# A change to a kernel

A Trainium2 kernel in Tile. Each change is traced through the code before it is run; then its result is given, and at the end why.

## The inputs

From the reference program:

~~~python
D_MODEL = 2048
BATCH = 1
SEQ = 512
DEPTH = 2
HEAD_DIM = 128
N_HEADS_NA = 6
N_HEADS_DIL = 6
N_HEADS_MEM = 4
W_NA = N_HEADS_NA * HEAD_DIM
W_DIL = N_HEADS_DIL * HEAD_DIM
W_MEM = N_HEADS_MEM * HEAD_DIM
MIX_WIDTH = W_NA + W_DIL + W_MEM
IN_SPLITS = (W_NA,) * 4 + (W_DIL,) * 4 + (W_MEM,) * 2
IN_COLS = sum(IN_SPLITS)
N_MEM = 256
GRID_W = 64
NA_WIN_ROWS = 8
NA_WIN_COLS = 16
NA_QCOL_BLOCK = 16
NA_KCOL_BLOCK = 32
DIL_CONFIGS = ((128, 1), (512, 4), (2048, 16))
ROPE_THETA = 10000.0
EPS = 1e-6
NEG = -1e30
SCALE = HEAD_DIM ** -0.5
kernel_name = "hybrid_natten_dilated_memory_encoder"
_drawn_inputs = setup_inputs
def setup_inputs(seed: int = 0) -> dict:
    key = jax.random.key(seed)
    ks = jax.random.split(key, 10)
    f32 = jnp.float32
    x = jax.random.normal(ks[0], (BATCH, SEQ, D_MODEL), f32)
    mem = jax.random.normal(ks[1], (BATCH, N_MEM, D_MODEL), f32)
    norm_g = 1.0 + 0.02 * jax.random.normal(ks[2], (DEPTH, D_MODEL), f32)
    w_in = jax.random.normal(ks[3], (DEPTH, D_MODEL, IN_COLS), f32) * D_MODEL ** -0.5
    na_rpb = 0.02 * jax.random.normal(ks[4], (DEPTH, N_HEADS_NA, 2 * NA_WIN_ROWS - 1, 2 * NA_WIN_COLS - 1), f32)
    mem_norm_g = 1.0 + 0.02 * jax.random.normal(ks[5], (D_MODEL,), f32)
    w_mem_kv = jax.random.normal(ks[6], (DEPTH, D_MODEL, 2 * W_MEM), f32) * D_MODEL ** -0.5
    w_out = jax.random.normal(ks[7], (DEPTH, MIX_WIDTH, D_MODEL), f32) * MIX_WIDTH ** -0.5
    final_g = 1.0 + 0.02 * jax.random.normal(ks[8], (D_MODEL,), f32)
    return {"x": x, "mem": mem, "norm_g": norm_g, "w_in": w_in, "na_rpb": na_rpb,
            "mem_norm_g": mem_norm_g, "w_mem_kv": w_mem_kv, "w_out": w_out, "final_g": final_g}
def setup_inputs(seed=0):
    import zlib
    import numpy as np
    out = dict(_drawn_inputs(seed))
    spreads = {}
    factors = {'norm_g': 8.0, 'na_rpb': 8.0, 'mem_norm_g': 8.0, 'final_g': 2.864}
    for name, (base, spread) in spreads.items():
        noise = np.random.default_rng([zlib.crc32(name.encode()), seed]).standard_normal(out[name].shape)
        drawn = base * np.exp(spread * noise) if base else spread * noise
        out[name] = __import__('jax').numpy.asarray(drawn.astype(out[name].dtype))
    for name, factor in factors.items():
        out[name] = (out[name] * factor).astype(out[name].dtype)
    return out
~~~

## The kernel

This version passes the check below.

~~~python
import math
from contextlib import ExitStack
import concourse.bass as bass
import concourse.tile as tile
from concourse import mybir
from concourse.masks import make_identity
from concourse._compat import with_exitstack
F32 = mybir.dt.float32
F32R = mybir.dt.float32r
I32 = mybir.dt.int32
BF16 = mybir.dt.bfloat16
AF = mybir.ActivationFunctionType
ALU = mybir.AluOpType
AX = mybir.AxisListType
PSUM = bass.MemoryType.PSUM
DRAM = bass.MemoryType.DRAM
P = 128
T = 512
D = 2048
KO = D // P
NL = 2
H_NA, H_DL, H_M = 6, 6, 4
NMEM = 256
SCALE = P ** -0.5
EPS = 1e-6
NEG = -1e30
ROWS = 8
W_HALF = 1024
W_BUFS = 4
AHEAD = 3
U_BUFS = 66
QK_PAIRS = 3
PAIRS = 4
TWO = {(s, h): QK_PAIRS for s, n in (("naq", 6), ("dlq", 6)) for h in range(n)}
TWO |= {("g", j): QK_PAIRS if j == 0 else PAIRS for j in range(0, 14, 2)}
PLAIN = 2
LAST = 2
WARM = 13
NA_TIMES = (7.0, 1.2, 3.0)
DIL_TIMES = (11.0, 1.3, 4.0)
MEM_TIMES = (4.0, 0.7, 3.5)
FIRST_LOADS = (0, 3, 2, 2, 2, 2, 2, 2)
SEQ = (
    [("v", 0)]
    + [("mv", 0)]
    + [("mk", h) for h in range(H_M)]
    + [("mq", h) for h in range(H_M)]
    + [(s, h) for h in range(4) for s in ("naq", "nak")]
    + [("v", 1)]
    + [(s, h) for h in range(4, 6) for s in ("naq", "nak")]
    + [(s, h) for h in range(2) for s in ("dlq", "dlk")]
    + [("v", 2)]
    + [(s, h) for h in range(2, 6) for s in ("dlq", "dlk")]
    + [("g", j) for j in range(16)]
    + [("o", j) for j in range(16)]
)
WPOS = {}
for _key in SEQ:
    WPOS[_key] = sum(4 if s in ("v", "mv") else 1 for s, _ in SEQ[:len(WPOS)])
MIX = [("m", h) for h in range(H_M)] + [("na", h) for h in range(H_NA)] + [("dl", h) for h in range(H_DL)]
NA_KB = [(0, 2), (0, 3), (1, 4), (2, 4)]
NA_COL = [0, 8, 24, 32]
NA_WIN = [128, 64, 64, 0]
NA_MASK = [0, 1, 1, 2]
NA_W = 256
@with_exitstack
def hybrid_kernel(ctx: ExitStack, tc: tile.TileContext, xT, memT, gains, rpbw, wts, cs_tab, dil_tab, na_tab, outT):
    nc = tc.nc
    cpool = ctx.enter_context(tc.tile_pool(name="cpool", bufs=1))
    sb = ctx.enter_context(tc.tile_pool(name="sb", bufs=2))
    ps = ctx.enter_context(tc.tile_pool(name="ps", bufs=1, space=PSUM))
    dpool = ctx.enter_context(tc.tile_pool(name="dpool", bufs=1, space=DRAM))
    uid = [0]
    def nm(s):
        uid[0] += 1
        return f"{s}_{uid[0]}"
    def f32t(tag, bufs, n=T):
        return sb.tile([P, n], F32, tag=tag, bufs=bufs, name=nm(tag))
    def f32rt(tag, bufs, n=T):
        return sb.tile([P, n], F32R, tag=tag, bufs=bufs, name=nm(tag))
    def u32():
        return f32t("u", U_BUFS)
    def u32r():
        return f32rt("u", U_BUFS)
    def tmp(n=T):
        return sb.tile([P, T], F32, tag="tmp", bufs=4, name=nm("tmp"))[:, :n]
    def x_tile(n):
        tag = ("p", "p", "p", "p", "pth", "pth", "ptl", "ptl")[n % 8]
        return f32t(tag, 4 if tag == "p" else 2)
    def acc_bank():
        return ps.tile([P, T], F32, tag="acc", bufs=4, name=nm("acc"))
    def sc_bank():
        return ps.tile([P, T], F32, tag="sc", bufs=3, name=nm("sc"))
    def stat():
        return sb.tile([P, 1], F32, tag="stat", bufs=24, name=nm("stat"))
    ones = cpool.tile([P, P], F32, tag="ones", name="ones")
    nc.gpsimd.memset(ones, 1.0)
    warm = cpool.tile([P, 1], F32, tag="warm", name="warm")
    eps = cpool.tile([P, 1], F32, tag="eps", name="eps")
    nc.gpsimd.memset(eps, EPS)
    x0 = x_tile(0)
    nc.scalar.dma_start(out=x0, in_=xT[0])
    g_sb = cpool.tile([P, 4 * KO], F32, tag="g_sb", name="g_sb")
    nc.scalar.dma_start(out=g_sb, in_=gains)
    ident = cpool.tile([P, P], F32, tag="ident", name="ident")
    make_identity(nc, ident)
    nc.scalar.activation(warm, ones[:, 0:1], AF.Exp)
    dil_sb = cpool.tile([P, 7 * P], F32, tag="dil_sb", name="dil_sb")
    rstd = cpool.tile([P, T], F32, tag="rstd", name="rstd")
    rstd_tok = cpool.tile([P, 4], F32, tag="rstd_tok", name="rstd_tok")
    rstd_m = cpool.tile([P, NMEM], F32, tag="rstd_m", name="rstd_m")
    rstd_mtok = cpool.tile([P, 2], F32, tag="rstd_mtok", name="rstd_mtok")
    ssq = cpool.tile([P, T], F32, tag="ssq", name="ssq")
    bank = sc_bank()
    for _ in range(WARM):
        nc.tensor.matmul(bank[:, :P], lhsT=ones, rhs=ones, start=True, stop=True)
    xs = dpool.tile([KO, P, T], F32, tag="xs", name="xs")
    ys = dpool.tile([KO, P, T], F32, tag="ys", name="ys")
    stream = []
    for layer in range(NL):
        at = 0
        twos = dict(TWO)
        twos.update({("o", j): PAIRS for j in range(PLAIN, KO if layer + 1 < NL else KO - LAST, 2)})
        second = False
        for key in SEQ:
            tiles = 4 if key[0] in ("v", "mv") else 1
            if second:
                second = False
            elif key in twos:
                two = {"at": at, "ns": twos[key]}
                stream += [(layer, key, part) for part in (
                    (at, 1), ("a", two), (at + 1, 1), ("b", two), ("s2 s4", two), ("s1 s3", two))]
                second = True
            else:
                stream += [(layer, key, (at + i // 2, i % 2)) for i in range(2 * tiles)]
            at += tiles
    ready = []
    used = [0]
    def load_half(layer, at, half, pieces, between):
        raw, hi, lo = f32t("wr", W_BUFS, W_HALF), f32rt("wh", W_BUFS, W_HALF), f32rt("wl", W_BUFS, W_HALF)
        n = W_HALF // pieces
        for c in range(0, W_HALF, n):
            nc.sync.dma_start(out=raw[:, c:c + n], in_=wts[layer, at, :, half * W_HALF + c:half * W_HALF + c + n])
            if c == 0:
                between()
            split(raw[:, c:c + n], hi[:, c:c + n], lo[:, c:c + n])
        return hi, lo
    def next_half(layer, key):
        n = used[0]
        assert stream[n][:2] == (layer, key)
        while len(ready) < min(n + 1 + AHEAD, len(stream)):
            m = len(ready)
            if isinstance(stream[m][2][0], str):
                ready.append(combine(stream[m][0], *stream[m][2]))
                continue
            def load_xs():
                for _ in range(FIRST_LOADS[m] if m < len(FIRST_LOADS) else 0):
                    load_x()
            if m > 0:
                load_xs()
            ready.append(load_half(stream[m][0], *stream[m][2], 2 if m == 0 else 1,
                                   load_xs if m == 0 else lambda: None))
        used[0] += 1
        w, ready[n] = ready[n], None
        return w
    def combine(layer, part, two):
        hi, lo = f32rt("wh", W_BUFS, W_HALF), f32rt("wl", W_BUFS, W_HALF)
        c = two["ns"] * P
        if part == "a":
            for i, name in enumerate("ab"):
                two[name] = f32t("wr", W_BUFS, W_HALF)
                nc.sync.dma_start(out=two[name], in_=wts[layer, two["at"] + i, :, :W_HALF])
            return split(two["a"], hi, lo)
        a, b = two["a"], two["b"]
        if part == "b":
            split(b[:, c:], hi[:, c:], lo[:, c:])
            a1, a2, b1, b2 = a[:, :c], a[:, T:T + c], b[:, :c], b[:, T:T + c]
            for out, x, y in ((b2, b1, b2), (b1, b1, a1), (a1, a1, b2), (a2, a2, a1)):
                nc.vector.tensor_tensor(out, x, y, ALU.add)
            return hi, lo
        w = a if part == "s2 s4" else b
        split(*(x.rearrange("p (h c) -> p h c", h=2)[:, :, :c] for x in (w, hi, lo)))
        return hi, lo
    def split(x, hi, lo):
        nc.scalar.copy(hi, x)
        nc.vector.tensor_tensor(lo, x, hi.bitcast(F32), ALU.subtract)
        return hi, lo
    def split_scaled(x, g, hi, lo):
        nc.scalar.activation(hi, x, AF.Copy, scale=g)
        nc.vector.scalar_tensor_tensor(lo, x, g, hi.bitcast(F32), ALU.mult, ALU.subtract)
        return hi, lo
    clock = [0.0]
    steps = []
    def pump():
        while steps and steps[0][0] <= clock[0]:
            steps.pop(0)[1]()
    def flush():
        while steps:
            steps.pop(0)[1]()
    def mm3(out, a, b, start, stop, parts=((0, 0), (0, 1), (1, 0)), shared=False):
        for n, (i, j) in enumerate(parts):
            nc.tensor.matmul(out, lhsT=a[i], rhs=b[j], start=start and n == 0, stop=stop and n == 2,
                             skip_group_check=shared)
        clock[0] += 3 * out.shape[-1] / 2400.0
    def gemm_t(l, key, act, n=T, beside=None):
        acc = acc_bank()
        for half in range(2):
            hi, lo = next_half(l, key)
            for k8 in range(8):
                if beside is not None and k8 % 4 == 0:
                    beside()
                ko = half * 8 + k8
                sl = slice(k8 * P, (k8 + 1) * P)
                mm3(acc[:, :n], (hi[:, sl], lo[:, sl]), act[ko], ko == 0, ko == KO - 1)
                pump()
        return acc
    def gemm_two(l, key, act, mixed, ns, take, tile2=lambda: f32t("pth", 2)):
        first, second, part = acc_bank(), acc_bank(), sc_bank()
        n = T // 2
        left, right = slice(0, n), slice(n, T)
        def plain(acc, w, k8s, kos, start=False):
            for k8, ko in zip(k8s, kos):
                sl = slice(k8 * P, (k8 + 1) * P)
                mm3(acc, (w[0][:, sl], w[1][:, sl]), act[ko], start and k8 == 0, False)
                pump()
        def product(out, w, c0, b, start=False, stop=False, shared=False):
            for i in range(ns):
                sl = slice(c0 + i * P, c0 + (i + 1) * P)
                mm3(out, (w[0][:, sl], w[1][:, sl]), b(i), start and i == 0, stop and i == ns - 1, shared=shared)
                pump()
        def half_of(k, ts):
            return lambda i: (act[k + i][0][:, ts], act[k + i][1][:, ts])
        def mixed_of(c):
            return lambda i: (mixed[i][c // 2][0][:, c % 2 * n:(c % 2 + 1) * n],
                              mixed[i][c // 2][1][:, c % 2 * n:(c % 2 + 1) * n])
        others = [k for k in range(8) if k % 4 >= ns]
        plain(first, next_half(l, key), range(8), range(8, KO), True)
        w = next_half(l, key)
        e1, e2, u2 = tile2(), tile2(), tmp(n)
        product(part[:, left], w, 0, half_of(0, left), start=True, stop=True, shared=True)
        nc.scalar.copy(e1[:, left], part[:, left])
        product(first[:, left], w, T, half_of(4, left))
        plain(first, w, others, others)
        plain(second, next_half(l, key), range(8), range(8, KO), True)
        w = next_half(l, key)
        plain(second, w, others, others)
        product(second[:, left], w, T, mixed_of(2), stop=True)
        w = next_half(l, key)
        product(part[:, left], w, 0, mixed_of(1), stop=True, shared=True)
        nc.scalar.copy(u2, part[:, left])
        product(first[:, right], w, T, half_of(4, right), stop=True)
        w = next_half(l, key)
        product(part[:, right], w, T, mixed_of(0), stop=True, shared=True)
        nc.vector.tensor_tensor(e1[:, right], part[:, right], u2, ALU.add)
        product(part[:, left], w, 0, mixed_of(3), stop=True, shared=True)
        nc.scalar.copy(e2[:, left], part[:, left])
        nc.vector.tensor_tensor(e1, first, e1, ALU.add)
        take(0, e1)
        nc.vector.tensor_tensor(e2[:, right], part[:, right], e2[:, left], ALU.add)
        nc.vector.tensor_tensor(e2, second, e2, ALU.subtract)
        take(1, e2)
    def seldom(work):
        turns = iter(range(100))
        return lambda: work() if next(turns) % 2 else None
    def whole(x):
        y = tmp()
        nc.vector.tensor_tensor(y, x[0].bitcast(F32), x[1].bitcast(F32), ALU.add)
        return y
    def mix_pair(y, z, tile2=lambda: f32t("p", 4)):
        n = T // 2
        c, d = tile2(), tile2()
        nc.vector.tensor_tensor(c[:, :n], y[:, :n], y[:, n:], ALU.subtract)
        nc.vector.scalar_tensor_tensor(c[:, n:], c[:, :n], -1.0, z[:, n:], ALU.mult, ALU.subtract)
        nc.vector.tensor_tensor(d[:, n:], z[:, n:], y[:, n:], ALU.subtract)
        nc.vector.tensor_tensor(d[:, :n], z[:, :n], c[:, n:], ALU.add)
        return split(c, u32r(), u32r()), split(d, u32r(), u32r())
    def gemm_v(l, key, act, ntok, hook=None, ko_first=False):
        accs = [acc_bank() for _ in range(ntok)]
        for q in range(8):
            hi, lo = next_half(l, key)
            if hook is not None:
                hook(q)
            if hook is not None and q == 0 and ko_first:
                for kk in range(2):
                    ts = [slice(t * P, (t + 1) * P) for t in range(ntok)]
                    sl = slice(kk * 512, (kk + 1) * 512)
                    for i, j in ((0, 0), (0, 1), (1, 0)):
                        w = (hi, lo)[j][:, sl]
                        for t in range(ntok):
                            nc.tensor.matmul(accs[t], lhsT=act[kk][i][:, ts[t]], rhs=w,
                                             start=kk + i + j == 0, stop=False)
                clock[0] += 6 * ntok * 512 / 2400.0
                continue
            for t in range(ntok):
                ts = slice(t * P, (t + 1) * P)
                for kk in range(2):
                    ko = 2 * q + kk
                    sl = slice(kk * 512, (kk + 1) * 512)
                    mm3(accs[t], (act[ko][0][:, ts], act[ko][1][:, ts]), (hi[:, sl], lo[:, sl]),
                        ko == 0, ko == KO - 1)
                    pump()
        return accs
    def add_square(src, first, n=T, acc=None):
        acc = ssq if acc is None else acc
        if first:
            nc.scalar.activation(acc[:, :n], src, AF.Square)
        else:
            sq = tmp(n)
            nc.scalar.activation(sq, src, AF.Square)
            eng = nc.vector if acc is ssq else nc.gpsimd
            eng.tensor_tensor(acc[:, :n], acc[:, :n], sq, ALU.add)
    def rsqrt(out, src_ps, n):
        a = sb.tile([P, 4], F32, tag="rs", bufs=4, name=nm("rs"))[:, :n]
        nc.vector.tensor_scalar(a, src_ps, 1.0 / D, EPS, ALU.mult, ALU.add)
        u = sb.tile([P, 4], F32, tag="rs", bufs=4, name=nm("rs"))[:, :n]
        nc.vector.tensor_scalar(out.bitcast(I32), a.bitcast(I32), -0.5, 1597463007.0, ALU.mult, ALU.add)
        for _ in range(3):
            nc.vector.tensor_tensor(u, out, out, ALU.mult)
            nc.vector.scalar_tensor_tensor(u, u, -0.5, a, ALU.mult, ALU.mult)
            nc.vector.scalar_tensor_tensor(out, u, 1.5, out, ALU.add, ALU.mult)
    def rms_sums(tok, n, *accs):
        nt = n // P
        pt = sc_bank()
        for t in range(nt):
            for i, acc in enumerate(accs):
                nc.tensor.matmul(pt[:, t:t + 1], lhsT=acc[:, t * P:(t + 1) * P], rhs=ones[:, 0:1],
                                 start=i == 0, stop=i == len(accs) - 1)
        rsqrt(tok, pt[:, :nt], nt)
        dg = tmp()
        for t in range(nt):
            c = slice(t * P, (t + 1) * P)
            nc.vector.tensor_scalar(dg[:, c], ident, tok[:, t:t + 1], None, ALU.mult)
        return dg
    def rms_rows(bc, dg, n):
        pb = sc_bank()
        for t in range(n // P):
            c = slice(t * P, (t + 1) * P)
            nc.tensor.matmul(pb[:, c], lhsT=ones, rhs=dg[:, c], start=True, stop=True)
        if bc is not None:
            nc.scalar.copy(bc, pb[:, :n])
        return pb
    def attend(name, q, score, v, order, first, gap, wait):
        out, probs, pts, bank = [], {}, {}, []
        def scores(qt):
            probs[qt] = score(qt)
        def transposes(n):
            tr = sc_bank()
            qs = order[n][1]
            w = len(qs) * P
            for i, (qt, col) in enumerate(qs):
                nc.tensor.transpose(tr[:, i * P:(i + 1) * P], probs[qt][:, col:col + P], ident)
            clock[0] += len(qs) * 0.107
            pts[n] = split(tr[:, :w], f32rt("pth", 2)[:, :w], f32rt("ptl", 2)[:, :w])
        def values(n):
            kt, qs = order[n]
            if n == 0:
                out.append(u32())
                bank.append(ps.tile([P, T], F32, tag="pv", bufs=1, name=nm("pv")))
            c0 = qs[0][0] * P
            mm3(bank[0][:, c0:c0 + len(qs) * P], v[kt], pts.pop(n), n == 0, n == len(order) - 1,
                ((0, 0), (1, 0), (0, 1)))
            if n == len(order) - 1:
                nc.scalar.copy(out[0], bank[0])
                nc.scalar.dma_start(out=ys[MIX.index(name)], in_=out[0])
        at = clock[0] + first
        for qt in range(4):
            steps.append((at, lambda qt=qt: scores(qt)))
            at += gap
        at += wait
        for n in range(len(order) + 1):
            if n < len(order):
                steps.append((at, lambda n=n: transposes(n)))
            if n > 0:
                steps.append((at, lambda n=n - 1: values(n)))
            at += 2 * gap
        steps.sort(key=lambda s: s[0])
    def softmax(s, neg_max, scale, src):
        l = stat()
        nc.scalar.activation(s, src, AF.Exp, bias=neg_max, scale=scale, accum_out=l)
        r = stat()
        nc.vector.reciprocal(r, l)
        nc.vector.tensor_scalar(s, s, r, None, ALU.mult)
    def biased_scores(q, k, qt, k0, w, bias, s):
        sc = sc_bank()
        qs = slice(qt * P, (qt + 1) * P)
        mm3(sc[:, :w], (q[0][:, qs], q[1][:, qs]), (k[0][:, k0:k0 + w], k[1][:, k0:k0 + w]), True, True)
        neg_max = stat()
        nc.vector.tensor_tensor_reduce(out=s, in0=sc[:, :w], in1=bias, scale=-1.0, scalar=3e38,
                                       op0=ALU.add, op1=ALU.min, accum_out=neg_max)
        softmax(s, neg_max, -1.0, s)
    def na_head(l, h, q, k, v, namask):
        e = sb.tile([P, 384], F32, tag="e", bufs=2, name=nm("e"))
        nc.sync.dma_start(out=e, in_=rpbw[l, h])
        nab = sb.tile([P, 3 * NA_W], F32, tag="nab", bufs=1, name=nm("nab"))
        def score(cb):
            m = slice(NA_MASK[cb] * NA_W, (NA_MASK[cb] + 1) * NA_W)
            if cb != 2:
                nc.gpsimd.tensor_tensor(nab[:, m], e[:, NA_WIN[cb]:NA_WIN[cb] + NA_W], namask[NA_MASK[cb]],
                                        ALU.add)
            s = f32t("p", 4)
            k0 = NA_COL[cb] * ROWS
            at = k0 - NA_KB[cb][0] * P
            if at:
                nc.gpsimd.memset(s[:, :at], 0.0)
                nc.gpsimd.memset(s[:, at + NA_W:at + NA_W + at], 0.0)
            biased_scores(q, k, cb, k0, NA_W, nab[:, m], s[:, at:at + NA_W])
            return s
        order = []
        for kt in (0, 3, 1, 2):
            order.append((kt, [(cb, (kt - NA_KB[cb][0]) * P) for cb in range(4) if NA_KB[cb][0] <= kt < NA_KB[cb][1]]))
        attend(("na", h), q, score, v, order, *NA_TIMES)
    def dil_head(h, q, k, v):
        def score(qt):
            s = f32t("p", 4)
            biased_scores(q, k, qt, 0, T, dil_sb[:, (3 - qt) * P:(7 - qt) * P], s)
            return s
        attend(("dl", h), q, score, v, [(kt, [(qt, kt * P) for qt in range(4)]) for kt in range(4)], *DIL_TIMES)
    def mem_head(h, q, mk, v):
        def score(qt):
            sc = sc_bank()
            qs = slice(qt * P, (qt + 1) * P)
            mm3(sc[:, :NMEM], (q[0][:, qs], q[1][:, qs]), mk, True, True)
            neg_max = stat()
            nc.vector.tensor_reduce(neg_max, sc[:, :NMEM], AX.X, ALU.max, negate=True)
            s = f32t("p", 4)
            softmax(s[:, :NMEM], neg_max, 1.0, sc[:, :NMEM])
            return s
        attend(("m", h), q, score, v, [(kt, [(qt, kt * P) for qt in range(4)]) for kt in range(2)], *MEM_TIMES)
    def act_tile(l, ko, x):
        return split_scaled(x, g_sb[:, l * KO + ko:l * KO + ko + 1], u32r(), u32r())
    xraw = [x0]
    diag = []
    squared = [0]
    def load_x():
        x = x_tile(len(xraw))
        nc.sync.dma_start(out=x, in_=xT[len(xraw)])
        xraw.append(x)
    act = []
    def next_act(l):
        ko = len(act)
        x = x_tile(ko)
        nc.sync.dma_start(out=x, in_=xs[ko])
        act.append(act_tile(l, ko, x))
    for l in range(NL):
        mem = []
        macc = sb.tile([P, NMEM], F32, tag="e", bufs=2, name=nm("macc")) if l == 0 else None
        def memory_tile():
            raw = u32()
            k2 = len(mem) // 2
            nc.sync.dma_start(out=raw.rearrange("p (k n) -> p k n", k=2),
                              in_=memT[2 * k2:2 * k2 + 2].rearrange("k p n -> p k n"))
            hi, lo = u32r(), u32r()
            for i in range(2):
                ko, c = 2 * k2 + i, slice(i * NMEM, (i + 1) * NMEM)
                mem.append(split_scaled(raw[:, c], g_sb[:, 2 * KO + ko:2 * KO + ko + 1], hi[:, c], lo[:, c]))
                if l == 0:
                    add_square(raw[:, c], ko == 0, NMEM, macc)
        def beside_first(q):
            if l > 0:
                while len(act) < min(2 * q + 6, KO):
                    next_act(l)
            else:
                tiles = range(len(act), min(2 * q + 4, KO))
                for ko in tiles:
                    act.append(act_tile(0, ko, xraw[ko]))
                while squared[0] < (0, 2, 5, 8, 11, 14, 16, 16)[q]:
                    add_square(xraw[squared[0]], squared[0] == 0)
                    squared[0] += 1
            if q >= 4:
                memory_tile()
            at = 6 if l == 0 else 3
            if q == at:
                diag.append(rms_sums(rstd_tok, T, ssq))
            if q == at + 1:
                rms_rows(rstd, diag.pop(), T)
        def beside_mv(q):
            if q < 4:
                memory_tile()
        def scaled(x, scale, out):
            nc.vector.scalar_tensor_tensor(out, x, scale, rstd, ALU.mult, ALU.mult)
            return split(out, u32r(), u32r())
        def turned(x, scale):
            u = tmp()
            nc.vector.scalar_tensor_tensor(u[64:], x[:64], scale, rope_s[:64], ALU.mult, ALU.mult)
            nc.vector.scalar_tensor_tensor(u[:64], x[64:], scale, rope_s[64:], ALU.mult, ALU.mult)
            nc.vector.scalar_tensor_tensor(x, x, scale, rope_c, ALU.mult, ALU.mult)
            nc.vector.tensor_tensor(x, x, u, ALU.add)
            return split(x, u32r(), u32r())
        def qk_tiles(key, rotate):
            out = []
            def take(i, x):
                scale = (SCALE, 1.0)[i]
                out.append(turned(x, scale) if rotate else scaled(x, scale, x))
            gemm_two(l, key, act, mixed, QK_PAIRS, take, u32)
            return out
        mixed = []
        def mix_acts():
            i = len(mixed)
            if i < QK_PAIRS:
                mixed.append(mix_pair(whole(act[i]), whole(act[4 + i]), u32))
        def v_split(accs, scales):
            out = []
            for t, acc in enumerate(accs):
                out.append(split_scaled(acc, scales[:, t:t + 1], u32r(), u32r()))
            return out
        def head_v(v, i):
            return [(hi[:, i * P:(i + 1) * P], lo[:, i * P:(i + 1) * P]) for hi, lo in v]
        def memory_heads():
            accs = gemm_v(l, ("mv", 0), mem, 2, beside_mv)
            mk = []
            for h in range(H_M):
                if h % 2 == 0:
                    hi, lo = u32r(), u32r()
                t = tmp(NMEM)
                c = slice((h % 2) * NMEM, (h % 2 + 1) * NMEM)
                if h == 0 and l == 0:
                    diag.append(rms_sums(rstd_mtok, NMEM, macc))
                acc = gemm_t(l, ("mk", h), mem, NMEM)
                if h == 0:
                    if l == 0:
                        rms_rows(rstd_m, diag.pop(), NMEM)
                    mv = v_split(accs, rstd_mtok)
                nc.vector.tensor_tensor(t, acc[:, :NMEM], rstd_m, ALU.mult)
                mk.append(split(t, hi[:, c], lo[:, c]))
            for h in range(H_M):
                q = scaled(gemm_t(l, ("mq", h), act, beside=seldom(mix_acts)), SCALE, tmp())
                mem_head(h, q, mk[h], head_v(mv, h))
        for n in range(H_NA + H_DL):
            if n % 4 == 0:
                v = v_split(gemm_v(l, ("v", n // 4), act, 4, beside_first if n == 0 else None,
                                   n == 0 and l == 0), rstd_tok)
            if n == 0:
                memory_heads()
                masks = [u32(), u32()]
                nc.sync.dma_start(out=masks[0], in_=na_tab[:, :T])
                nc.sync.dma_start(out=masks[1][:, :NA_W], in_=na_tab[:, T:])
                namask = [masks[0][:, :NA_W], masks[0][:, NA_W:], masks[1][:, :NA_W]]
            if n == H_NA - 1:
                if l == 0:
                    nc.sync.dma_start(out=dil_sb, in_=dil_tab)
                rope_c, rope_s = u32(), u32()
                for table, rows in ((rope_c, cs_tab[0]), (rope_s, cs_tab[1])):
                    nc.sync.dma_start(out=table, in_=rows)
                    nc.gpsimd.tensor_tensor(table, table, rstd, ALU.mult)
            if n < H_NA:
                na_head(l, n, *qk_tiles(("naq", n), False), head_v(v, n % 4), namask)
            else:
                dil_head(n - H_NA, *qk_tiles(("dlq", n - H_NA), True), head_v(v, n % 4))
        gated = []
        def head():
            y = u32()
            nc.sync.dma_start(out=y, in_=ys[len(gated)])
            gated.append(y)
            return y
        def gate(z, y):
            e = tmp()
            nc.vector.tensor_tensor(e, z, rstd, ALU.mult)
            nc.scalar.activation(e, e, AF.Silu)
            nc.vector.tensor_tensor(y, y, e, ALU.mult)
        for j in range(KO):
            if ("g", j) in TWO:
                y = [head(), head()]
                gemm_two(l, ("g", j), act, mixed, TWO["g", j], lambda i, z: gate(z, y[i]), u32)
                if j == 0:
                    for i in range(QK_PAIRS, PAIRS):
                        mixed.append(mix_pair(whole(act[i]), whole(act[4 + i])))
            elif ("g", j - 1) not in TWO:
                y = head()
                gate(gemm_t(l, ("g", j), act), y)
        assert not steps
        mix = [split(y, u32r(), u32r()) for y in gated]
        act = []
        out = []
        mixed = []
        def load_old(j):
            old = f32t("p", 4)
            nc.sync.dma_start(out=old, in_=xT[j] if l == 0 else xs[j])
            return old
        def new_x(j, x):
            add_square(x, j == 0)
            if l + 1 < NL:
                nc.sync.dma_start(out=xs[j], in_=x)
            else:
                nc.scalar.activation(x, x, AF.Copy, scale=g_sb[:, 3 * KO + j:3 * KO + j + 1])
                out.append(x)
        for j in range(PLAIN):
            old = load_old(j)
            acc = gemm_t(l, ("o", j), mix)
            x = u32()
            nc.vector.tensor_tensor(x, acc, old, ALU.add)
            new_x(j, x)
            for i in range(j * PAIRS // PLAIN, (j + 1) * PAIRS // PLAIN):
                mixed.append(mix_pair(gated[i], gated[PAIRS + i]))
        end = KO if l + 1 < NL else KO - LAST
        for j in range(PLAIN, end, 2):
            olds = [load_old(j), load_old(j + 1)]
            def take(i, e):
                x = u32()
                nc.vector.tensor_tensor(x, e, olds[i], ALU.add)
                new_x(j + i, x)
            gemm_two(l, ("o", j), mix, mixed, PAIRS, take)
            if l + 1 < NL and j == end - 4:
                for _ in range(4):
                    next_act(l + 1)
        mixed = None
    cols = range(KO - LAST, KO)
    olds, ws = {}, {}
    for j in cols:
        olds[j] = u32()
        nc.sync.dma_start(out=olds[j], in_=xs[j])
        out.append(u32())
    n = T // 2
    spans = [slice(0, n), slice(n, T)]
    squares = [[ssq[:, ts]] for ts in spans]
    def project(half, j, between=None):
        ts = spans[half]
        acc = acc_bank()
        if j not in ws:
            ws[j] = [next_half(NL - 1, ("o", j)) for _ in range(2)]
        for ko in range(KO):
            w, sl = ws[j][ko // 8], slice(ko % 8 * P, (ko % 8 + 1) * P)
            mm3(acc[:, :n], (w[0][:, sl], w[1][:, sl]), (mix[ko][0][:, ts], mix[ko][1][:, ts]), ko == 0, ko == KO - 1)
            if between is not None and ko == 5:
                between()
        x = out[j][:, ts]
        nc.vector.tensor_tensor(x, acc[:, :n], olds[j][:, ts], ALU.add)
        sq = tmp(n)
        nc.scalar.activation(sq, x, AF.Square)
        squares[half].append(sq)
        nc.scalar.activation(x, x, AF.Copy, scale=g_sb[:, 3 * KO + j:3 * KO + j + 1])
    nc.scalar.activation(warm, out[KO - LAST - 1][:, 0:1], AF.Abs_reciprocal_sqrt)
    def scales(half):
        pb = sc_bank()[:, :n]
        for i, sq in enumerate(squares[half]):
            nc.tensor.matmul(pb, lhsT=ones, rhs=sq, start=i == 0, stop=i == LAST)
        r, a, u = tmp(n), f32t("p", 4)[:, :n], f32t("p", 4)[:, :n]
        nc.scalar.activation(r, pb, AF.Abs_reciprocal_sqrt, bias=eps, scale=1.0 / D)
        nc.vector.tensor_scalar(a, pb, 1.0 / D, EPS, ALU.mult, ALU.add)
        nc.vector.tensor_tensor(u, r, r, ALU.mult)
        nc.vector.scalar_tensor_tensor(u, u, -0.5, a, ALU.mult, ALU.mult)
        nc.vector.scalar_tensor_tensor(r, u, 1.5, r, ALU.add, ALU.mult)
        return r
    def finish(half, bc):
        ts = spans[half]
        j0 = 0
        for k in (1, 3, 4, 4, 4):
            y = f32t("wr", W_BUFS, W_HALF).rearrange("p (j n) -> p j n", j=4)
            for j in range(k):
                nc.vector.tensor_tensor(y[:, j], out[j0 + j][:, ts], bc, ALU.mult)
            nc.sync.dma_start(out=outT[j0:j0 + k, :, ts].rearrange("j p n -> p j n"), in_=y[:, :k])
            j0 += k
    for j in cols:
        project(0, j)
    for j in cols:
        project(1, j, (lambda: finish(0, scales(0))) if j == cols[0] else None)
    finish(1, scales(1))
GRID_W, CB = 64, 16
def _tables(np):
    tok = np.arange(T).reshape(ROWS, GRID_W).T.reshape(T)
    half = P // 2
    inv = np.power(np.float32(10000.0), -np.arange(half, dtype=np.float32) / np.float32(half)).astype(np.float32)
    ang = tok.astype(np.float32)[None, :] * inv[:, None]
    cos, sin = np.cos(ang).astype(np.float32), np.sin(ang).astype(np.float32)
    cs = np.stack([np.concatenate([cos, cos]), np.concatenate([sin, -sin])])
    c, r = np.divmod(np.arange(P), ROWS)
    dlt = ((r[None, None] - r[:, None, None]) * GRID_W + (np.arange(7)[None, :, None] - 3) * CB
           + c[None, None] - c[:, None, None])
    n = (np.abs(dlt) <= 64).astype(int) + ((dlt % 4 == 0) & (np.abs(dlt) <= 256)) + (dlt % 16 == 0)
    dil = np.array([NEG, 0.0, math.log(2.0), math.log(3.0)], np.float32)[n].reshape(P, 7 * P)
    na = []
    for cb in (0, 1, 3):
        start = np.clip(cb * CB + c - CB // 2, 0, GRID_W - CB)
        kc = NA_COL[cb] + np.arange(NA_W) // ROWS
        ok = (kc[None] >= start[:, None]) & (kc[None] < start[:, None] + CB)
        na.append(np.where(ok, 0.0, NEG).astype(np.float32))
    return tok, cs, dil, np.concatenate(na, axis=1)
def _layout(np, i):
    tok, cs, dil, na = _tables(np)
    w_in, w_kv, w_out = (np.asarray(i[k], np.float32) for k in ("w_in", "w_mem_kv", "w_out"))
    start = {}
    at = 0
    for name, width in zip(("naq", "nak", "nav", "nag", "dlq", "dlk", "dlv", "dlg", "mq", "mg"),
                           (768,) * 8 + (512,) * 2):
        start[name] = at
        at += width
    wts = np.empty((NL, 80, P, D), np.float32)
    for l in range(NL):
        at = 0
        vcols = np.concatenate([w_in[l][:, start["nav"]:start["nav"] + 768],
                                w_in[l][:, start["dlv"]:start["dlv"] + 768]], axis=1)
        rows = np.concatenate([np.arange(P) + {"m": 12, "na": 0, "dl": 6}[s] * P + h * P for s, h in MIX])
        for s, j in SEQ:
            if s in ("v", "mv"):
                a = w_kv[l][:, 512:] if s == "mv" else vcols[:, j * 512:(j + 1) * 512]
                wts[l, at:at + 4] = a.reshape(4, 4, P, 512).transpose(0, 2, 1, 3).reshape(4, P, D)
                at += 4
                continue
            if s == "mk":
                a = w_kv[l][:, j * P:(j + 1) * P]
            elif s == "o":
                a = w_out[l][rows, j * P:(j + 1) * P]
            elif s == "g":
                head, h = MIX[j]
                c0 = start[head + "g"] + h * P if head != "m" else start["mg"] + h * P
                a = w_in[l][:, c0:c0 + P]
            else:
                a = w_in[l][:, start[s] + j * P:start[s] + (j + 1) * P]
            wts[l, at] = a.reshape(KO, P, P).transpose(1, 0, 2).reshape(P, D)
            at += 1
    gains = np.concatenate([np.asarray(g, np.float32).reshape(KO, P).T for g in
                            (i["norm_g"][0], i["norm_g"][1], i["mem_norm_g"], i["final_g"])], axis=1)
    pad = np.pad(np.asarray(i["na_rpb"], np.float32), ((0, 0), (0, 0), (0, 0), (16, 16)))
    rpbw = np.stack([pad[:, :, 7 - r:15 - r, 15 - c:63 - c].swapaxes(2, 3) for c in range(CB) for r in range(ROWS)],
                    axis=2).reshape(NL, H_NA, P, 48 * ROWS)
    return {
        "xT": np.ascontiguousarray(np.asarray(i["x"], np.float32)[0][tok].T).reshape(KO, P, T),
        "memT": np.ascontiguousarray(np.asarray(i["mem"], np.float32)[0].T).reshape(KO, P, NMEM),
        "gains": np.ascontiguousarray(gains),
        "rpbw": np.ascontiguousarray(rpbw),
        "wts": wts,
        "cs": np.ascontiguousarray(cs),
        "dil": np.ascontiguousarray(dil),
        "na": np.ascontiguousarray(na),
    }, tok
def kernel(**inputs):
    import numpy as np
    import concourse.bacc as bacc
    from concourse.bass_utils import run_bass_kernel_spmd
    arrays, tok = _layout(np, inputs)
    nc = bacc.Bacc("TRN2", target_bir_lowering=False, num_devices=1, dynamic_dma_scratch_size=1024)
    feeds, args = {}, []
    for name, a in arrays.items():
        feeds[f"in_{name}"] = a
        args.append(nc.dram_tensor(f"in_{name}", a.shape, F32, kind="ExternalInput").ap())
    args.append(nc.dram_tensor("outT", (KO, P, T), F32, kind="ExternalOutput").ap())
    with tile.TileContext(nc) as tc:
        hybrid_kernel(tc, *args)
    r = run_bass_kernel_spmd(nc, [feeds], core_ids=[0])
    got = np.asarray(r.results[0]["outT"]).reshape(D, T)
    out = np.empty((1, T, D), np.float32)
    out[0, tok] = got.T
    return out
~~~

## The check

Each version is built for the chip and then run in the instruction-level simulator with its race detector on. The run must end, and the outputs must be finite and agree with the reference within bounds. A version can fail by a data race, a semaphore race, a deadlock, NaN or inf, wrong values, a read of memory that it has not written, or a refusal by the build. The simulator fills memory that was never written with NaN and refuses most reads of bytes that still belong to an earlier tile. Tile gives a tile its slot at its first write; tiles of one tag take their slots in the order in which the code first writes them, while other ready work may be reordered; a deadlock over slots is found when the kernel is built.

## Change 1, to the kernel above

~~~diff
--- before.py
+++ after.py
@@ -28,10 +28,11 @@
 W_HALF = 1024
 W_BUFS = 4
 AHEAD = 3
-U_BUFS = 66
+U_BUFS = 67
 QK_PAIRS = 3
 PAIRS = 4
 TWO = {(s, h): QK_PAIRS for s, n in (("naq", 6), ("dlq", 6)) for h in range(n)}
+TWO["mq", 2] = QK_PAIRS
 TWO |= {("g", j): QK_PAIRS if j == 0 else PAIRS for j in range(0, 14, 2)}
 PLAIN = 2
 LAST = 2
@@ -98,10 +99,10 @@
     warm = cpool.tile([P, 1], F32, tag="warm", name="warm")
     eps = cpool.tile([P, 1], F32, tag="eps", name="eps")
     nc.gpsimd.memset(eps, EPS)
+    g_sb = cpool.tile([P, 4 * KO], F32, tag="g_sb", name="g_sb")
+    nc.scalar.dma_start(out=g_sb, in_=gains)
     x0 = x_tile(0)
     nc.scalar.dma_start(out=x0, in_=xT[0])
-    g_sb = cpool.tile([P, 4 * KO], F32, tag="g_sb", name="g_sb")
-    nc.scalar.dma_start(out=g_sb, in_=gains)
     ident = cpool.tile([P, P], F32, tag="ident", name="ident")
     make_identity(nc, ident)
     nc.scalar.activation(warm, ones[:, 0:1], AF.Exp)
@@ -522,9 +523,12 @@
                     mv = v_split(accs, rstd_mtok)
                 nc.vector.tensor_tensor(t, acc[:, :NMEM], rstd_m, ALU.mult)
                 mk.append(split(t, hi[:, c], lo[:, c]))
-            for h in range(H_M):
+            for h in range(2):
                 q = scaled(gemm_t(l, ("mq", h), act, beside=seldom(mix_acts)), SCALE, tmp())
                 mem_head(h, q, mk[h], head_v(mv, h))
+            def take(i, x):
+                mem_head(2 + i, scaled(x, SCALE, x), mk[2 + i], head_v(mv, 2 + i))
+            gemm_two(l, ("mq", 2), act, mixed, QK_PAIRS, take, u32)
         for n in range(H_NA + H_DL):
             if n % 4 == 0:
                 v = v_split(gemm_v(l, ("v", n // 4), act, 4, beside_first if n == 0 else None,
@@ -643,7 +647,7 @@
     def finish(half, bc):
         ts = spans[half]
         j0 = 0
-        for k in (1, 3, 4, 4, 4):
+        for k in ((1, 3, 4, 4, 4), (2, 4, 4, 3, 2, 1))[half]:
             y = f32t("wr", W_BUFS, W_HALF).rearrange("p (j n) -> p j n", j=4)
             for j in range(k):
                 nc.vector.tensor_tensor(y[:, j], out[j0 + j][:, ts], bc, ALU.mult)
~~~

### Trace

1. Hunks in order.
 - `U_BUFS = 67`: tag "u" gains one 2 KiB slot.
 - `TWO["mq", 2] = QK_PAIRS`: the weight stream for mq 2 and 3 becomes six paired parts.
 - `g_sb` and its DMA now precede `x0` on the scalar queue.
 - `memory_heads`: heads 0 and 1 keep `gemm_t`; heads 2 and 3 come from one `gemm_two`, whose `take` calls `mem_head`. Tags u, p, sc, acc, pv, pth, ptl and the `steps` list are touched.
 - `finish`: the group sizes for half 1 become (2,4,4,3,2,1).

2. Does 67 fit? In bytes per partition, with small tiles padded to 32:
 - cpool: ones 512, warm 32, eps 32, g_sb 256, ident 512, dil_sb 3584, rstd 2048, rstd_tok 32, rstd_m 1024, rstd_mtok 32, ssq 2048, giving 10112.
 - sb: u 137216, tmp 8192, p 8192, pth and ptl 8192, wr/wh/wl 49152, stat 768, e 3072, nab 3072, rs 128, giving 217984.
 - The sum is 228096. The Trainium skill's SBUF page gives 224 KiB active, 229376; `dynamic_dma_scratch_size=1024`, taken as bytes per partition, leaves 228352. It fits by 256 bytes, barring small builder constants that are not printed.

3. Does the stream match its consumers? In SEQ, ("mq",2) is followed by ("mq",3), so `second` skips the latter, and `at` advances by one for each. `gemm_two` calls `next_half(l, key)` six times with key ("mq",2), and six entries bear that key. The assert holds.

4. Is `mixed` full when mq 2 reads it? Each `gemm_t` calls `beside` four times, at k8 = 0 and 4 of both halves; `seldom` works on the odd turns, so twice. Head 0 makes pairs 0 and 1, head 1 makes pair 2. `mixed[i]` for i in 0..2 exists. `mixed = []` is bound before `memory_heads()` runs.

5. Is `scaled(x, SCALE, x)` legal in `take`? x is a "u" tile in SBUF, fully written by the add into e1 or the subtract into e2, and `rstd` was written in `rms_rows`. VectorE updates it elementwise in place, then `split` makes two u tiles. Nothing is wrong there.

6. Slots of "u" at the pair: act 32, v 8, mv 4, mk 4, mixed 12 make 60; e1, e2, q2 and q3 add 6, making 66 of 67. Outs of heads 0 and 1 leave through DMAs that need none of these. This point does not block.

7. When do the two heads run? `take(0, e1)` and `take(1, e2)` have only VectorE work between them: no `mm3`, so `clock[0]` is unchanged, and no `pump`. Both `attend` calls compute `at = clock[0] + first` from the same c. Steps of each: scores at c+4.0, 4.7, 5.4, 6.1; first transposes at c+10.3. `steps.sort` is stable, so the code order is h2q0, h3q0, h2q1, h3q1, h2q2, h3q2, h2q3, h3q3, and only then head 2's transposes.

8. Are there enough probability tiles? Each `score` takes `s = f32t("p", 4)`, first written by the Exp in `softmax`. The first four writes fill all four slots: h2q0, h3q0, h2q1, h3q1. The fifth, h2q2, needs one of them released. h2q0's last readers are `nc.tensor.transpose(tr[:, ...], probs[qt][:, col:col + P], ident)` for kt = 0 and kt = 1. The same holds for the other three.

9. Could reordering issue those transposes early? Their target is `tr = sc_bank()`, tag "sc" with bufs=3. In code order the sc tiles of all eight scores come before any tr. The sc tile of h2q2 is read by `softmax`'s Exp, which writes the blocked p tile, so it is not released. h3q2 and h2q3 take the other two sc slots and stick likewise, since their p tiles come after h2q2. h3q3's sc tile waits, and tr stands behind it. Thus h2q2's p slot waits for tr, tr waits for sc slots, and these wait for h2q2's p slot. The circle is closed on every schedule.

10. Was this avoided before? The old loop ran `gemm_t`, about 16 × 0.64 = 10.2 µs of clock, between two `mem_head` calls. Head h's scores, ending at +6.1, then preceded those of h+1, and each group of four p tiles met its own transposes first.

11. Remaining hunks. `g_sb` is still loaded before `act_tile` reads it, and Tile tracks that dependency. In `finish`, 2+4+4+3+2+1 = 16 and every k is at most 4, the width of y; half 0 keeps its tuple. Both are sound.

12. Forecast: the build should find a slot deadlock over "p" and "sc" when memory heads 2 and 3 interleave in layer 0. It is certain by count and is met before any run. The tight SBUF total is the only other concern and appears to fit.

Verdict before the run: it deadlocks (chance of passing: 4 in 100).

### Result

The version deadlocked.

~~~text
DeadlockException: Deadlock detected!
Tile nab_500_2250 (needed by I-2314, InstTensorTensor from kernel.py::399) is waiting for a slot of tag 'nab' of pool 'sb' (bufs=1); all of that tag's slots are held by nab_438_1969.
Tile sc_395_1749 (needed by I-1750, InstMatmult from kernel.py::203) is waiting for a slot of tag 'sc' of pool 'ps' (bufs=3); all of that tag's slots are held by sc_380_1713, sc_385_1725, sc_390_1737.
Tile p_382_1719 (needed by I-1721, InstActivation from kernel.py::380) is waiting for a slot of tag 'p' of pool 'sb' (bufs=4); all of that tag's slots are held by p_362_1671, p_367_1683, p_372_1695, p_377_1707.
Tile e_622_2818 (needed by I-2819, InstDMACopy from kernel.py::394) is waiting for a slot of tag 'e' of pool 'sb' (bufs=2); all of that tag's slots are held by e_499_2248, e_561_2534.
Tile wr_479_2150 (needed by I-2151, InstDMACopy from kernel.py::173) is waiting for a slot of tag 'wr' of pool 'sb' (bufs=4); all of that tag's slots are held by wr_428_1903, wr_429_1905, wr_430_1928, wr_471_2120.
Tile wh_431_1929 (needed by I-1932, InstTensorCopy from kernel.py::186) is waiting for a slot of tag 'wh' of pool 'sb' (bufs=4); all of that tag's slots are held by wh_342_1563, wh_400_1764, wh_421_1852, wh_426_1901.
If the tiles on a line above must be live at the same time, raise bufs= for their tag or give some of them another tag.
  line 740, in kernel: with tile.TileContext(nc) as tc:
~~~

## Trying a fix

Steps 7 to 9 found this fault. The message shows p_382 (I-1721, the Exp of h2q2) behind p_362, p_367, p_372 and p_377, and sc_395, the scores of h3q3, behind sc_380, sc_385 and sc_390. Head 3's scores must follow head 2's last transposes.

~~~diff
--- before.py
+++ after.py
@@ -417,5 +417,5 @@
             return s
         attend(("dl", h), q, score, v, [(kt, [(qt, kt * P) for qt in range(4)]) for kt in range(4)], *DIL_TIMES)
-    def mem_head(h, q, mk, v):
+    def mem_head(h, q, mk, v, after=0.0):
         def score(qt):
             sc = sc_bank()
@@ -427,5 +427,6 @@
             softmax(s[:, :NMEM], neg_max, 1.0, sc[:, :NMEM])
             return s
-        attend(("m", h), q, score, v, [(kt, [(qt, kt * P) for qt in range(4)]) for kt in range(2)], *MEM_TIMES)
+        attend(("m", h), q, score, v, [(kt, [(qt, kt * P) for qt in range(4)]) for kt in range(2)],
+               MEM_TIMES[0] + after, *MEM_TIMES[1:])
     def act_tile(l, ko, x):
         return split_scaled(x, g_sb[:, l * KO + ko:l * KO + ko + 1], u32r(), u32r())
@@ -528,5 +529,5 @@
                 mem_head(h, q, mk[h], head_v(mv, h))
             def take(i, x):
-                mem_head(2 + i, scaled(x, SCALE, x), mk[2 + i], head_v(mv, 2 + i))
+                mem_head(2 + i, scaled(x, SCALE, x), mk[2 + i], head_v(mv, 2 + i), 8.0 * i)
             gemm_two(l, ("mq", 2), act, mixed, QK_PAIRS, take, u32)
         for n in range(H_NA + H_DL):
~~~

Head 2's last transposes stand at c+11.7, head 3's scores at c+12.0 to c+14.1, so four p slots serve each head in turn. Head 3 finishes its values at c+21.1, before head na 0 scores at about c+26.5. Its q, mk and mv tiles live longer, but the count of u at the next e1 is 65 of 67. The narrow SBUF total and the numbers of the paired product remain the risks. Chance of passing: 86 in 100.

The patched version passed the check.

The run confirms that with head 3 delayed by 8.0 the build finds a schedule and outputs pass; the patched version was not run on a chip. The patch cures the fault by placing all of head 3's scores after head 2's last transposes; head 2's last values, at c+13.1, still stand between head 3's scores at c+12.7 and c+13.4. "Head 3's scores must follow head 2's last transposes" is stricter than the slots require: by count, one score of head 3 could stand before them, its sc tile waiting for a p slot, with `part` of the next product in the second sc slot and the third left for each `tr` in turn. The delay is sufficient, not necessary. "about c+26.5" omits about 6.8 of clock added by the steps themselves: about c+33.4. "65 of 67" should be 63, q2 being released before e1.

## Why change 1 failed

The rule that decides is Tile's: tiles of one tag are first written in code order, and each waits for a slot to be released. It comes from the statement under "The check"; the cycle follows from code and message.

In the passing kernel a `gemm_t`, at least 10.24 of clock, stood between two `mem_head` calls. That spacing protected the same `attend` and `score` lines. The nab, e, wr and wh lines are likely consequences.

On a chip. The build stops while the instructions are being ordered, so no program exists and nothing reaches a chip.

The trace in hindsight. The forecast was right, and steps 7 to 9 decided it; they hold.

Step 6's 66 "u" tiles is an upper bound: the first mk pair is released after head 1's last scores, and e1 before q3 is split. No line of the message shows tag "u" waiting, which agrees with its conclusion. Step 2 rested on a guess about the scratch unit and unprinted constants. The patched version keeps `U_BUFS = 67` and passes, so the total fits, though the unit stays unsettled. The trace named no second fault, and the run of the patched version showed none.

To carry over. When a change moves the scores or transposes of two heads closer together, recompute their order. Count the probability tiles first written before the transposes that release them, and the PSUM tiles whose readers wait for such a slot, and check that a PSUM slot is left for those transposes.
